# Four-layer modulated transformer with gated-delta, attention and mLSTM mixers

A Trainium2 kernel in Tile, and a series of changes to it. Each change is traced through the code, then its result is given.

The kernel runs four layers over 256 context and 256 latent tokens, each a mixer (`gdn`, `attention`, `mlstm`, `gdn`) followed by `mlp`. Dense products split each fp32 operand into a high and a low float32r part and accumulate three matmul passes in PSUM; ScalarE and VectorE evacuate them into tiles of the 32-slot tag `u` and the 8-slot tag `v`. Every layer has a 96-column modulation tile `self.mod[li]`, 48 columns per stream: layers 0 and 1 get it from TensorE through `proj_start` and `fill`, layers 2 and 3 from VectorE row products in `row_step`, paced by `proj` and completed by `row_until`. Tile orders engines and DMAs by the accesses it tracks, and grants the slots of each tag in code order.

## The inputs

The reference program's inputs, by name, type and shape:

~~~text
x: float32 [1, 256, 1024]
c: float32 [1, 1024]
ctx: float32 [1, 256, 1024]
c_ctx: float32 [1024]
w_mod: float32 [4, 1024, 6144]
b_mod: float32 [4, 6144]
ln_g: float32 [4, 2, 1024]
ln_b: float32 [4, 2, 1024]
w_in_a: float32 [2, 1024, 4128]
conv_a: float32 [2, 5, 3072]
a_log_a: float32 [2, 2, 8]
dt_bias_a: float32 [2, 2, 8]
norm_a: float32 [2, 128]
w_out_a: float32 [2, 1024, 1024]
w_in_b: float32 [1, 1024, 3072]
lam_b: float32 [1, 4, 64]
subln_b: float32 [1, 128]
w_out_b: float32 [1, 1024, 1024]
w_in_c: float32 [1, 1024, 3088]
gate_bias_c: float32 [1, 4, 4]
norm_c: float32 [1, 1024]
w_out_c: float32 [1, 1024, 1024]
w1: float32 [4, 1024, 4096]
w2: float32 [4, 4096, 1024]
~~~

## The kernel

This version passes the check below. Parts that the changes do not touch are left out, as marked.

~~~python
import math
from contextlib import ExitStack
import numpy as np
import concourse.bass as bass
import concourse.tile as tile
from concourse import mybir
from concourse._compat import with_exitstack
F32 = mybir.dt.float32
F32R = mybir.dt.float32r
I32 = mybir.dt.int32
AF = mybir.ActivationFunctionType
ALU = mybir.AluOpType
AX = mybir.AxisListType
P = 128
D = 1024
NT = 512
NS = 256
DEPTH = 4
ALPHA = (2.0 * DEPTH) ** 0.25
EPS = 1e-6
LN_EPS = 1e-5
LAM_INIT = 0.8 - 0.6 * math.exp(-0.3)
NEG = -1.0e30
LO, HI = slice(0, NT), slice(NT, 2 * NT)
CTX = slice(0, NS)
LAT = slice(NS, NT)
STREAM = (CTX, LAT)
BOTH = (0, 1)
WPRI = 300
NU, NV = 32, 8
WRAW, WHL, WM = 3, 2, 4
KEEP = 4
NFIRST, NSTART = 4, 5
STARTTAGS = "dddoo"
SSTEP = 1
START_ORDER = "W0 W1 W2 M0 C0 m1 U00 n1 W3 U10 C1 U20 U30 W4 U01 m2 n2 U11 C2 U21 U31 U40 U41 m3 n3 U02 C3 U12 U22 U32 U42 U03 U13 U23 U33 U43"
MODTAG = "oos"
AHEAD = 1
MODS = ((0, 2, 3, 4, 7, 8, 10, 12, 13, 14, 16, 20, 22, 23, 24, 25, 26, 27, 28), (8, 11, 12, 14, 16, 20, 21, 22, 24, 28))
LAG = 1
UPLAG = 1, 0
TV = 4, 4, 4
VT = "dddo"
AM = 0, 1, 1, 1, 1, 1, 0, 0, 1, 1, 1, 0
MM = 1, 0, 2, 2, 2, 1, 0
PREP = 6
AW, KW = "wm", "raw"
CPRI = 200
VPRI = 200
QPRI = 200
SY = (2, 2)
QKIN = 0, 0
QKW = (6, 0)
GJ = 31
XY = 0, 0, 0, 0
APRI = 200
STAGS = "sds"
RPRI = 100
NORM = 0, 1, 12, 0, 12, 20, 18
VADD = 1, 2, 3
HACT = 1,
RACT = 1,
TAGS = "dddo"
TURNS = ((0, 4), (0, 4)), ((4, 8), (0, 1)), ((4, 8), (1, 2)), ((4, 8), (2, 4))
PACE = (((1, 1, 1, 1, 1, 1, 2), (2,)), ((1, 1, 3, 0, 1, 1, 2), (2,)))
QW = 1
JOBS = ('K03 K10 K11 K12 K13 Z00 Q00 Q01 Q02 Z01 Q03 Q10 Q11 Q12 Z02 Z03 Z10 V00 Z11 Q13 Z12 Z13 V10 V01 V02 V03 V11 V12 V13', 'K03 K10 Z00 K11 Q00 Q01 Q10 Z01 Z10 Z11 K12 K13 Q11 V00 Z02 Z03 Q02 V01 Z12 V02 V03 Q12 V10 Q03 Z13 V11 V12 V13 Q13')
ORDER = ((0, 1, 2, 3), (1, 0, 3, 2))
ROWMOD = (2, 3)
ROWPACE = {0: 0.9, 1: 0.9, 2: 1.0}
ROWMIX = {1: 0.5, 2: 0.5}
OFF = {}
_n = 0
for _name, _w in (("b_mod", 4 * 48), ("ln_g", 64), ("ln_b", 64), ("conv", 240), ("norm_a", 2), ("a_log", 32),
                  ("dt_bias", 32), ("subln", 1), ("gate_bias", 16), ("norm_c", 8), ("c", 16)):
    OFF[_name] = _n
    _n += _w
NPAR = _n
COFF = {}
# ... lines 80 to 83 left out
NCONST = _n
QUAD = [(2 * d + b // 2, b % 2, d, b) for d in range(2) for b in range(4)]
def s32(n, s=32):
    return slice(s * n, s * n + s)
def c128(c):
    return slice(128 * c, 128 * c + 128)
def chain_of(*gens):
    for g in gens:
        yield from g
def span(streams):
    return slice(0, NT) if len(streams) == 2 else STREAM[streams[0]]
class Net:
    def __init__(self, ctx, tc, ins, out, layers, dbg):
        self.tc, self.nc, self.ins, self.out, self.dbg = tc, tc.nc, ins, out, dbg
        self.layers = layers
        mk = lambda name, bufs, **k: ctx.enter_context(tc.tile_pool(name=name, bufs=bufs, **k))
        self.const = mk("const", 1)
        self.small = mk("small", 2)
        self.wp = mk("wp", 3)
        self.up = mk("up", NU)
        self.dram = mk("dram", 2, space=bass.MemoryType.DRAM)
        self.psp = mk("psp", 1, space=bass.MemoryType.PSUM)
    def u(self, name, cols=1024):
        if cols <= NT:
            return self.up.tile([P, cols], F32, tag="v", name=name, bufs=NV)
        return self.up.tile([P, cols], F32, tag="u", name=name)
    def ps(self, name="psd", tag="d"):
        return self.psp.tile([P, NT], F32, tag=tag, name=name, bufs={"d": 3, "s": 3, "o": 2}[tag])
    def sm(self, name, n, bufs=2):
        return self.small.tile([P, n], F32, tag=name, name=name, bufs=bufs)
    def cst(self, name):
        return self.cons[:, COFF[name]:COFF[name] + 128]
    def par(self, name, i, n=1):
        return self.pars[:, OFF[name] + i:OFF[name] + i + n]
    def load(self, out, src):
        with self.tc.issue_after(self.asked) if self.asked is not None else ExitStack():
            return self.nc.sync.dma_start(out=out, in_=src).ins
    def wblock(self, src, keep=False, queue="sync", tag="raw"):
        nc = self.nc
        with self.tc.high_priority(offset=WPRI):
            raw = self.wp.tile([P, 1024], F32, tag=tag, name="raw", bufs={"raw": WRAW, "wm": WM}[tag])
            if queue == "sync":
                self.load(raw, src)
            else:
                getattr(nc, queue).dma_start(out=raw, in_=src)
            if keep:
                hi, lo = (self.u(n)[:, :].bitcast(F32R) for n in ("khi", "klo"))
            else:
                hi, lo = (self.wp.tile([P, 1024], F32R, tag=n, name=n, bufs=WHL)[:, :] for n in ("whi", "wlo"))
            nc.scalar.copy(hi, raw)
            nc.vector.tensor_tensor(out=lo, in0=raw, in1=hi.bitcast(F32), op=ALU.subtract)
        return hi, lo
    def dense(self, w, act, ps, streams=BOTH):
        nc = self.nc
        hi, lo = w
        c = span(streams)
        for k in range(8):
            rh, rl = act[k]
            s = c128(k)
            nc.tensor.matmul(ps[:, c], hi[:, s], rh[:, c], start=k == 0, stop=False)
            nc.tensor.matmul(ps[:, c], hi[:, s], rl[:, c], start=False, stop=False)
            self.mm = nc.tensor.matmul(ps[:, c], lo[:, s], rh[:, c], start=False, stop=k == 7).ins
    def proj(self, src, act, streams=BOTH, w=None):
        ps = self.ps()
        self.dense(w or self.wblock(src), act, ps, streams)
        self.tick()
        self.credit += self.pace
        while self.credit >= 1.0:
            self.credit -= 1.0
            self.row_step()
        return ps
    def heads(self, kind, j):
        w = self.ins["w_in_a"][j] if kind == 0 else self.ins[("", "w_qk_b", "w_qkog_c")[kind]]
        return [w[b] for b in ((8, 9, 10, 32, 11, 0), (0, 8, 1, 9, 2, 10), (0, 4, 1, 16, 5, 2))[kind]]
    def prepare_first(self, srcs, early=WHL):
        self.ahead = [self.wblock(s, keep=i >= early, tag=AW) for i, s in enumerate(srcs)]
    def proj_first(self, srcs, act, streams=BOTH):
        if self.start:
            return self.proj_start(srcs[:NSTART], act)
        ws = self.ahead
        pss = [self.ps(tag=t) for t in TAGS]
        def run(c, turns):
            for ks, bs in turns:
                for k in range(*ks):
                    for w, ps in list(zip(ws, pss))[slice(*bs)]:
                        yield from self.passes(w, act, ps, k, c)
        all_ = lambda g: [None for _ in g]
        if len(streams) == 2:
            fill = run(CTX, (((0, 8), (0, NFIRST)),))
            self.beside(self.norm, fill)
            all_(fill)
            all_(self.norm)
            self.chain = None
# ... lines 177 to 181 left out
    def passes(self, w, act, ps, k, c):
        for i, (lhs, rhs) in enumerate(((w[0], act[k][0]), (w[0], act[k][1]), (w[1], act[k][0]))):
            self.nc.tensor.matmul(ps[:, c], lhs[:, c128(k)], rhs[:, c], start=k == 0 and i == 0, stop=k == 7 and i == 2)
            yield
    def proj_start(self, srcs, act):
# ... lines 187 to 190 left out
        def fetch(q):
            ws = []
            for g in range(4):
                w = self.u("wm0") if q else self.wp.tile([P, 1024], F32, tag="wm", name="wm", bufs=WM)
                self.load(w, self.ins["w_mod"][li, q, g])
                ws.append(w)
            x = self.u("x0")
            r = self.load(x.rearrange("p (b t) -> p b t", b=2), self.ins["x"][:, 2 * q:2 * q + 2])
            if q == 3:
                self.asked = r
            parts.append((ws, x))
        def operand(q):
            self.mod_cols(li, mods[q], (q,))
            self.affine(li, None, li, 0, aff, 2 * q, 2)
            for s in BOTH:
                for _ in self.emit_h([parts[q][1].rearrange("p (b t) -> p b t", b=2)[:, :, STREAM[s]]], q, s, aff, act, step=SSTEP):
                    pass
        with self.tc.high_priority(offset=1000):
            fetch(0)
        for q in range(1, 4):
            fetch(q)
        ws = []
        pss = [self.ps(tag=t) for t in STARTTAGS]
        with self.tc.manual_schedule(engines={getattr(mybir.EngineType, e) for e in ("PE", "Activation", "DVE")}):
# ... lines 215 to 231 left out
    def split(self, src, hi, lo):
        self.nc.scalar.copy(hi, src)
        self.nc.vector.tensor_tensor(out=lo, in0=src, in1=hi.bitcast(F32), op=ALU.subtract)
    def new_act(self, nm, n=8):
        r = []
        for _ in range(n):
            t = self.u(nm)
            r.append((t[:, HI].bitcast(F32R), t[:, LO].bitcast(F32R)))
        return r
    def new_h(self):
        pairs = [tuple(self.u(n).bitcast(F32R) for n in ("hh", "hl")) for _ in range(4)]
        return [(hi[:, c], lo[:, c]) for hi, lo in pairs for c in (LO, HI)] + pairs
    def setup(self):
        nc = self.nc
        self.cons = self.const.tile([P, NCONST], F32, name="cons")
        self.pars = self.const.tile([P, NPAR], F32, name="pars")
# ... lines 248 to 253 left out
        self.sil = self.const.tile([P, 8, 38], F32, name="sil")
# ... lines 255 to 257 left out
        self.sel = self.const.tile([P, 8], F32, name="sel")
        nc.vector.tensor_reduce(out=self.sel, in_=self.cst("ident").rearrange("p (g x) -> p x g", g=4)[:, 0:8], op=ALU.add, axis=AX.X)
        self.onesd = self.const.tile([P, 128], F32, name="onesd")
        nc.vector.memset(self.onesd, 1.0 / D)
        self.bias = {}
        for v in (LN_EPS, EPS):
            self.bias[v] = self.const.tile([P, 1], F32, name=f"bias{len(self.bias)}")
            nc.vector.memset(self.bias[v], v)
        def scaled(name, src, f):
            t = self.const.tile([P, src.shape[1]], F32, name=name)
            nc.vector.tensor_scalar(out=t, in0=src, scalar1=f, scalar2=None, op0=ALU.mult)
            return t
# ... lines 270 to 285 left out
    def later(self, n, f, *a):
        self.lag.append([n, f, a])
    def tick(self):
        now = [e for e in self.lag if e[0] <= 1]
        self.lag = [[n - 1, f, a] for n, f, a in self.lag if n > 1]
        for _, f, a in now:
            f(*a)
    def flush(self):
        while self.lag:
            self.tick()
    def mod_chunk(self, li, q, u, n, ws, gs=range(4)):
        nc = self.nc
        if li not in self.mod:
            self.mod[li] = self.sm("mod", 96, 3)
        if u == 0 and gs[0] == 0:
            self.mps = self.ps("modps", self.mod_tag)
        for g in gs:
            for i in range(2):
                r = 32 * (2 * (g % 2) + i)
                nc.tensor.matmul(self.mps[r:r + 32, :], self.sil[:, 2 * g + i, 6 - 2 * u:38 - 2 * u],
                                 ws[g][:, 512 * i:512 * i + 512], start=u == 0 and g < 2, stop=u == n - 1 and g >= 2,
                                 tile_position=(0, r))
        if u == n - 1 and gs[-1] == 3:
            sb = self.u("modsb", NT)
            nc.scalar.copy(sb, self.mps)
            return sb
    def behind_mm(self, i):
        self.tc.add_manual_dep(i.ins, self.mm.name, mybir.DependencyInfo(mybir.DependencyClass.NoSync, mybir.DependencyReason.DATA),
                               reason="behind_mm")
    def row_setup(self):
        nc = self.nc
        self.silr = [self.u("silr") for _ in BOTH]
        for s in BOTH:
            x, t = self.silr[s], self.u("silt")
            self.behind_mm(nc.gpsimd.dma_start(out=x, in_=self.ins["c_rows"][s:s + 1].to_broadcast([P, D])))
            nc.scalar.activation(t, x, AF.Tanh, scale=0.5)
            nc.vector.scalar_tensor_tensor(out=x, in0=t, scalar=1.0, in1=x, op0=ALU.add, op1=ALU.mult)
    def row_load(self):
        if self.row_loads:
            li, b = self.row_loads.pop(0)
            w = self.wp.tile([P, D], F32, tag="wm", name="wrow", bufs=WM)
            self.behind_mm(self.nc.gpsimd.dma_start(out=w, in_=self.ins["w_mod_rows"][ROWMOD.index(li), b]))
            self.row_ws.append(w)
    def row_step(self, n=1):
        nc = self.nc
        for _ in range(n):
            if not self.rows:
                return
            if self.silr is None:
                self.row_setup()
                self.row_load()
                self.row_load()
            li, b, s, new, done = self.rows.pop(0)
            if li not in self.mod:
                self.mod[li] = self.sm("mod", 96, 3)
            if new:
                self.row_load()
                self.row_w = self.row_ws.pop(0)
            o = 48 * s + b
            out = self.up.tile([P, D], mybir.dt.bfloat16, tag="v", name="rowp", bufs=NV)
            nc.vector.scalar_tensor_tensor(out=out, in0=self.row_w, scalar=0.5, in1=self.silr[s], op0=ALU.mult, op1=ALU.mult,
                                           accum_out=self.mod[li][:, o:o + 1])
            if done:
                o = 48 * s + b - 7
                nc.vector.tensor_tensor(out=self.mod[li][:, o:o + 8], in0=self.mod[li][:, o:o + 8],
                                        in1=self.par("b_mod", li * 48 + b - 7, 8), op=ALU.add)
    def row_until(self, li, b):
        while self.rows and (self.rows[0][0] < li or self.rows[0][0] == li and self.rows[0][1] < b):
            self.row_step()
    def mod_cols(self, li, sb, qs):
# ... lines 356 to 360 left out
        for u, q in enumerate(qs):
# ... lines 362 to 364 left out
            for k in range(v):
                o, w = (8 * k + 2 * q, 2) if v == 2 else (4 * q, 4)
                nc.vector.tensor_tensor(out=m[:, :, o:o + w],
                                        in0=pt[:, 0:4 * n].rearrange("p (t x) -> p x t", t=4)[:, 2 * u:2 * u + 2, w * k:w * k + w],
                                        in1=bias[:, o:o + w].unsqueeze(1).to_broadcast([P, 2, w]), op=ALU.add)
    def mvec(self, li, s, j, b=0, n=8):
        o = 48 * s + 8 * j + b
        return self.mod[li][:, o:o + n]
    def affine(self, li, lnk, nli, j, ab=None, b0=0, n=8):
        nc = self.nc
        a, b = ab or (self.sm("affA", 16), self.sm("affB", 16))
        for s in (1,) if nli == self.layers[-1] and j >= 2 else BOTH:
            ss = slice(8 * s + b0, 8 * s + b0 + n)
            sh, sc = self.mvec(nli, s, j, b0, n), self.mvec(nli, s, j + 1, b0, n)
            if lnk is None:
                nc.vector.tensor_scalar(out=a[:, ss], in0=sc, scalar1=1.0, scalar2=None, op0=ALU.add)
                nc.vector.tensor_copy(b[:, ss], sh)
            else:
                o = (li * 2 + lnk) * 8
                nc.vector.scalar_tensor_tensor(out=a[:, ss], in0=sc, scalar=1.0, in1=self.lng[:, o:o + 8], op0=ALU.add, op1=ALU.mult)
                nc.vector.scalar_tensor_tensor(out=b[:, ss], in0=sc, scalar=1.0, in1=self.par("ln_b", o, 8), op0=ALU.add, op1=ALU.mult)
                nc.vector.tensor_tensor(out=b[:, ss], in0=b[:, ss], in1=sh, op=ALU.add)
        return a, b
    def emit_h(self, xs, p0, s, aff, act, r=None, step=2):
        nc = self.nc
        def low(t, hi, lo):
            for i in range(0, 2, step):
                e = slice(i, i + step)
                self.behind[1:] = [self.dve("tensor_tensor", out=lo[:, e], in0=t[:, e], in1=hi[:, e].bitcast(F32), op=ALU.subtract)]
        todo = None
        for p, x in enumerate(xs, p0):
            x = x.rearrange("p (b t) -> p b t", b=2) if len(x.shape) == 2 else x
            if r is not None:
                for i in range(0, 2, step):
                    self.dve("tensor_tensor", out=x[:, i:i + step], in0=x[:, i:i + step], in1=r.unsqueeze(1).to_broadcast([P, step, NS]), op=ALU.mult)
            hi, lo = (t.rearrange("p (b t) -> p b t", b=2)[:, :, STREAM[s]] for t in act[8 + p])
            t = self.u("hf", NT).rearrange("p (b t) -> p b t", b=2)
            for i in range(2):
                k = 8 * s + 2 * p + i
                A, B = (a[:, k:k + 1] for a in aff)
# ... lines 405 to 407 left out
                else:
                    self.dve("tensor_scalar", out=t[:, i], in0=x[:, i], scalar1=A, scalar2=B, op0=ALU.mult, op1=ALU.add)
            if todo:
                low(*todo)
            todo = t, hi, lo
            yield NORM[4]
        low(*todo)
    def load_res(self, first, streams):
        nc = self.nc
        self.xa = {}
        for s in streams:
            ts = [self.u("xa") for _ in range(2)]
            for i, t in enumerate(ts):
                src = self.ins["x"] if first else self.spill
                nc.gpsimd.dma_start(out=t.rearrange("p (b t) -> p b t", b=4), in_=src[:, 4 * i:4 * i + 4, STREAM[s]])
                if first:
                    nc.scalar.mul(t, t, ALPHA)
            self.xa[s] = ts
    def xs(self, s, b, n=1):
        return self.xa[s][b // 4][:, NS * (b % 4):NS * (b % 4 + n)]
    def residual(self, ps, li, j, b, s, acc=None):
        nc = self.nc
        x = self.xs(s, b)
        self.dve("scalar_tensor_tensor", out=x, in0=ps[:, STREAM[s]], scalar=self.mvec(li, s, j, b, 1), in1=x, op0=ALU.mult, op1=ALU.add)
        if acc is not None and 0 < b < 7:
            self.dve("tensor_tensor", out=acc, in0=self.xs(s, 0) if b == 1 else acc, in1=x, op=ALU.add)
    def layer_norm(self, li, lnk, s, acc, aff, act, spill=None, other=(), alone=False):
        nc = self.nc
        mu = self.ps("mu", "s")[:, CTX]
        yield NORM[0]
        nc.tensor.matmul(mu, self.onesd, acc, start=True, stop=False)
        yield NORM[1]
        nc.tensor.matmul(mu, self.onesd, self.xs(s, 7), start=False, stop=True)
        var = self.ps("var", "s")[:, CTX]
        blocks = lambda t, n: t.rearrange("p (b t) -> p b t", b=n)
        over = lambda t, n: t.unsqueeze(1).to_broadcast([P, n, NS])
        yield NORM[2]
        step = 1 if alone else 2
# ... lines 446 to 503 left out
    def dve(self, name, **k):
        with self.tc.issue_after(self.chain[0]) if self.chain else ExitStack():
            i = getattr(self.nc.vector, name)(**k).ins
        if self.chain is not None:
            self.chain[:] = [i]
        return i
    def beside(self, norm, fill):
        for n in norm:
            for _ in range(n):
                if next(fill, True):
                    return
    def out_norm(self, srcs, operand, li, gate, lnk, streams, aff, act, spill=None, ahead=()):
        last = range(8 - KEEP, 8) if len(streams) == 2 else ()
        acc = {s: self.u("acc", NS) for s in streams}
        for b in range(8 - len(last)):
            if not last and ahead and b == PREP:
                self.prepare_first(ahead, 0)
            ps = self.proj(srcs[b], operand, streams)
            for s in streams:
                self.residual(ps, li, gate, b, s, acc[s])
        if lnk == 0 and li % 3 != 1:
            self.tc.keep_in_program_order(self.nc.scalar.preload_act_table_set("natural_log_exp_and_others"))
        kept = [self.wblock(srcs[b], keep=True, tag=KW) for b in last]
        norm = lambda s, *other: self.layer_norm(li, lnk, s, acc[s], aff, act, spill, *other)
        if not last:
            for s in streams:
                with self.tc.manual_schedule(engines={mybir.EngineType.DVE, mybir.EngineType.Activation}):
                    for _ in norm(s, (), True):
                        pass
            return
        def half(s):
            for b, w in zip(last, kept):
                ps = self.ps()
                for k in range(8):
                    yield from self.passes(w, operand, ps, k, STREAM[s])
                with self.tc.high_priority(offset=RPRI):
                    self.residual(ps, li, gate, b, s, acc[s])
        self.region.enter_context(self.tc.manual_schedule(engines={mybir.EngineType.PE}))
        for _ in half(0):
            pass
        self.chain = []
        if ahead:
            self.prepare_first(ahead)
        first, fill = norm(0), half(1)
        self.beside(first, fill)
        for _ in fill:
            pass
        self.norm = norm(1, first)
# ... lines 552 to 562 left out
    def mlp(self, li, act, streams, aff, nact, spill, ahead):
# ... lines 564 to 566 left out
        def up(qt, f):
            if f == 0:
                us[qt] = self.new_act("u", 0)
            if qt == 0 and f == 0:
                first.extend(self.proj_first([self.ins["w1"][li, i] for i in range(8)], act, streams))
            ps = first.pop(0) if first else self.proj(self.ins["w1"][li, qt * 8 + f], act, streams)
            us[qt] += self.new_act("u", 1)
            hi, lo = us[qt][f]
            r = self.u("relu", NT)[:, cs]
            nc.scalar.activation(r, ps[:, cs], AF.Relu)
            nc.scalar.activation(r, r, AF.Square)
            self.split(r, hi[:, cs], lo[:, cs])
        first = []
        todo = [(qt, f) for qt in range(4) for f in range(8)]
        for qt in range(4):
            self.pace = ROWPACE.get(li, 0.0) if qt < 3 else 0.0
            n = 8 + (UPLAG[len(streams) - 1] if qt < 3 else 0)
            while todo and todo[0][0] * 8 + todo[0][1] < 8 * qt + n:
                up(*todo.pop(0))
            if qt == 3:
                self.row_until(li + 1, 48 if li + 1 == self.layers[-1] else 16)
                self.out_norm([self.ins["w2"][li, qt, b] for b in range(8)], us[qt], li, 5, 1, streams, aff(), nact, spill, ahead)
                break
            for b in range(8):
                ps = self.proj(self.ins["w2"][li, qt, b], us[qt], streams)
                for s in streams:
                    self.residual(ps, li, 5, b, s)
    def run(self):
        self.setup()
        L = self.layers
        act = self.new_h()
        self.start = L[:1]
        self.todo = [(li, q) for li in L if li not in ROWMOD for q in range(12)][4:]
        for li in ROWMOD:
            for b in range(48):
                ss = BOTH if li < L[-1] or b < 16 else (1,)
                self.rows += [(li, b, s, s == ss[0], b % 8 == 7) for s in ss]
        self.row_loads = [(li, b) for li in ROWMOD for b in range(48)]
        for n, li in enumerate(L):
            last = n == len(L) - 1
            need = not last
            kind, j = li % 3, li // 3
            streams = BOTH if need else (1,)
            self.mod_tag = MODTAG[kind]
            self.pace = ROWMIX.get(n, 0.0)
            o = self.mix(kind, j, li, act, need)
            self.pace = 0.0
            self.row_until(li + 1, 0)
            self.fill(len([c for c in self.todo if c[0] == li or need and c[0] == L[n + 1] and c[1] < 4]))
            self.fill(len(self.todo) % 4)
            self.flush()
            self.load_res(n == 0, streams)
# ... lines 619 to 624 left out
            if not last:
                nact = self.new_h()
                spill = self.dram.tile([P, 8, NT], F32, tag="spill", name="spill")
            self.mlp(li, act, streams, lambda: None if last else self.affine(li, 1, L[n + 1], 0), nact, spill,
                     () if last else self.heads(L[n + 1] % 3, L[n + 1] // 3)[:NFIRST])
            self.spill = spill
            act = nact
    def fill(self, n=1):
        for li, q in self.todo[:n]:
            self.tick()
            ws = []
            for g in range(4):
                ws.append(self.wp.tile([P, 1024], F32, tag="wm", name="wm", bufs=WM))
                self.load(ws[-1], self.ins["w_mod"][li, q, g])
            sb = self.mod_chunk(li, q, q % 4, 4, ws)
            if q % 4 == 3:
                self.later(1, self.mod_cols, li, sb, range(q - 3, q + 1))
        self.todo = self.todo[n:]
    def weave(self, n, dense, *gens):
        for f in dense:
            f()
            with self.tc.high_priority(offset=APRI):
                for _ in range(n):
# ... lines 648 to 653 left out
    def mix(self, kind, j, li, act, need):
        return getattr(self, ("gdn", "attention", "mlstm")[kind])(j, li, act, need)
# ... lines 656 to 671 left out
    def gdn_gates(self, j, ps, G):
# ... lines 673 to 712 left out
        drow = self.dram.tile([64, 128], F32, tag="gcd", name="gcd")
# ... lines 714 to 731 left out
        def silu():
            nc.scalar.activation(th, y, AF.Tanh)
            nc.vector.scalar_tensor_tensor(out=y, in0=th, scalar=1.0, in1=y, op0=ALU.add, op1=ALU.mult)
# ... lines 735 to 746 left out
    def gdn_compact(self, comp, bn, hf):
        cv = comp.rearrange("p (i m) -> p m i", i=32)
        for q, lo, d, b in QUAD:
            o = 16 * lo + 8 * hf
            self.nc.scalar.copy(cv[s32(q), o:o + 8, :], bn[d][hf][s32(b), :, s32(b)])
    def gdn_inverse(self, bn, comp, g):
# ... lines 753 to 755 left out
        G = self.u("G")
        nc.vector.transpose(out=G[0:64].rearrange("p (i j) -> p i j", i=32), in_=comp[0:64].rearrange("p (i m) -> p i m", i=32))
        nc.vector.transpose(out=G[64:128].rearrange("p (j i) -> p i j", i=32), in_=comp[64:128].rearrange("p (i m) -> p i m", i=32))
        W = self.u("W")
# ... lines 760 to 777 left out
        R = [r.rearrange("p (x m) -> p m x", x=32) for r in (R1, R2)]
# ... lines 779 to 822 left out
        H = (slice(0, 64), slice(64, 128))
# ... lines 824 to 855 left out
    def gdn_chain(self, g, G, st, chunks):
# ... lines 857 to 863 left out
        def decay(c):
            e = E[c] = self.gc_row(G, c, g)
            ev = e.rearrange("p (d h t) -> p d h t", d=2, h=4)
            for d in range(2):
                nc.gpsimd.affine_select(out=ev[:, d], in_=ev[:, d], pattern=[[0, 4], [1 - 2 * d, 128]], base=0,
                                        channel_multiplier=2 * d - 1, compare_op=ALU.is_ge, fill=NEG)
            for d in range(2):
                for h in range(4):
                    nc.scalar.activation(ev[:, d, h], ev[:, d, h], AF.Exp, bias=col("ngc", c, d, h))
# ... lines 873 to 878 left out
        for c in range(4):
# ... lines 880 to 893 left out
            if c in chunks:
                if QKIN[self.lastg]:
                    self.gdn_qk(g, st, c, E[c])
                else:
                    st["ed"][c] = self.dram.tile([P, 1024], F32, tag=f"ed{g}{c}", name="ed", bufs=1)
# ... lines 899 to 903 left out
    def gdn_qk(self, g, st, c, e):
# ... lines 905 to 912 left out
        st["qkm"][c] = self.dram.tile([P, 1024], F32, tag=f"qkm{g}{c}", name="qkm", bufs=1)
        nc.sync.dma_start(out=st["qkm"][c], in_=e)
    def gdn_qks(self, g, st, chunks):
        while len(st["qn"]) < 4:
            yield
        for c in chunks:
            while c not in st["ed"]:
                yield
            e = self.u("row")
            self.nc.gpsimd.dma_start(out=e, in_=st["ed"][c])
            self.gdn_qk(g, st, c, e)
            yield
    def gc_row(self, G, c, g, d=None, out=None):
        r0, n = (8 * (2 * c + g), 8) if d is None else (8 * (2 * c + g) + 4 * d, 4)
        e = self.u("row") if out is None else out
        self.nc.gpsimd.dma_start(out=e.rearrange("p (x t) -> p x t", x=n),
                                 in_=G["drow"][r0:r0 + n, :].unsqueeze(0).to_broadcast([P, n, 128]))
        return e
# ... lines 931 to 944 left out
    def gdn_scan(self, g, j, G, st, chunks):
# ... lines 946 to 950 left out
        for s in range(4):
# ... lines 952 to 960 left out
            if s == 0:
                X = [[vR(h, cc[d]) for h in range(4)] for d in range(2)]
            else:
# ... lines 964 to 970 left out
                X = [[xt[:, c128(4 * d + h)] for h in range(4)] for d in range(2)]
# ... lines 972 to 1027 left out
            S = Sn
# ... lines 1029 to 1031 left out
    def gdn_norm(self, sx, st, ms, o):
        nc = self.nc
        q8 = slice(8 * sx, 8 * sx + 8)
        nc.vector.scalar_tensor_tensor(out=ms[:, q8], in0=ms[:, q8], scalar=1.0 / 128.0, in1=st["qe"][:, q8], op0=ALU.mult, op1=ALU.add)
        rs = self.rsqrt_small(ms[:, q8], 8, "orn")
        for i in range(8):
            nc.scalar.mul(o[:, c128(i)], o[:, c128(i)], rs[:, i:i + 1])
        st["on"][sx] = o
        yield
# ... lines 1041 to 1056 left out
    def gdn(self, j, li, act, need):
# ... lines 1058 to 1063 left out
        G = {}
# ... lines 1065 to 1067 left out
        def k_job(g, i):
            st = sts[g]
            ps = pre.pop((8, i), None) if g == 0 else None
            ps = ps or self.proj(src[j, 8 + 4 * g + i], act)
            t = self.u("kq")
            st["kq"].append(t)
            self.conv_silu(j, 8 + 4 * g + i, ps, t[:, LO], BOTH)
            self.later(2, self.norms, t[:, LO], (0, 1, 2, 3), st["ss"], i, 1.0, EPS)
            self.later(2, st["kn"].append, i)
# ... lines 1077 to 1086 left out
        def v_job(g, i):
            st = sts[g]
            t = self.u("kv")
            st["kv"].append(t)
            ps = self.proj(src[j, 16 + 4 * g + i], act)
            v = self.conv_silu(j, 16 + 4 * g + i, ps, None, BOTH)
            self.later(2, natural, t, st, i, v)
# ... lines 1094 to 1103 left out
        def z_job(g, i):
# ... lines 1105 to 1110 left out
            if i % 2:
                t = self.dram.tile([P, 2, NT], F32, tag=f"z{g}{i}", name="z", bufs=1)
                nc.sync.dma_start(out=t[:, :, cs], in_=self.zt.rearrange("p (i t) -> p i t", i=2)[:, :, cs])
                sts[g]["zd"].append(t)
        def z_load(g):
            for t in sts[g]["zd"]:
                z = self.u("z")
                nc.gpsimd.dma_start(out=z.rearrange("p (i t) -> p i t", i=2)[:, :, cs], in_=t[:, :, cs])
                sts[g]["z"].append(z)
            yield
# ... lines 1121 to 1123 left out
        def prep(g):
            while len(sts[g]["kn"]) < 4 or QKIN[self.lastg] and len(sts[g]["qn"]) < 4:
                yield
            self.gdn_prep(g, G, sts[g])
            yield
# ... lines 1129 to 1179 left out
    def rope_evac(self, ps, out, rope, scale):
        nc = self.nc
        nc.scalar.mul(out[:, CTX], ps[:, CTX], scale)
        sw = self.u("sw", NS)
        nc.vector.stream_shuffle(sw, ps[:, LAT], [(k + 16) % 32 for k in range(32)])
        nc.vector.scalar_tensor_tensor(out=out[:, LAT], in0=ps[:, LAT], scalar=scale, in1=rope[:, 0:NS], op0=ALU.mult, op1=ALU.mult)
        nc.vector.scalar_tensor_tensor(out=sw, in0=sw, scalar=scale, in1=rope[:, NS:2 * NS], op0=ALU.mult, op1=ALU.mult)
        nc.vector.tensor_tensor(out=out[:, LAT], in0=out[:, LAT], in1=sw, op=ALU.add)
# ... lines 1188 to 1257 left out
    def attention(self, j, li, act, need):
        nc = self.nc
        rope = self.u("rope", NT)
        nc.gpsimd.dma_start(out=rope, in_=self.ins["rope"])
        lam = self.u("lam", NS)
        nc.gpsimd.dma_start(out=lam, in_=self.ins["lam"].to_broadcast([P, NS]))
        lt, ls, nlam = self.sm("lamt", 64, 1), self.sm("lams", 2, 1), self.sm("nlam", 1, 1)
        for i in range(2):
# ... lines 1266 to 1274 left out
        def p_job(h, i):
            ps = first[2 * h + i] if 2 * h + i < NFIRST else self.proj(src[8 * i + h], act)
            if i == 0:
                qk[h] = self.u("qk")
            self.rope_evac(ps, qk[h][:, HI if i else LO], rope, 1.0 if i else 64.0 ** -0.5)
        def v_job(g):
            return self.v_block(self.ins["w_v_b"][g], act, lambda t, ps: nc.scalar.copy(vals[t][:, 512 * g:512 * g + 512], ps))
        def s_job(h):
            for sc[h] in self.att_scores(qk.pop(h), nlam):
                yield
        def t_job(h):
            if h % 4 == 0:
                om[h // 4] = [], self.sm("ams", 16)
            os, ms = om[h // 4]
            if h % 2 == 0:
                self.onat = self.u("onat")
            os.append(self.onat[:, 512 * (h % 2):512 * (h % 2) + 512])
            yield from self.att_values(h, sc.pop(h), vals, os[-1], ms)
        step = lambda g: lambda: next(g, None)
        P_ = lambda h: [lambda: p_job(h, 0), lambda: p_job(h, 1)] if h >= NFIRST // 2 else []
        V_ = lambda g: [step(v)] * 4 if (v := v_job(g)) else []
        M_ = lambda n: [lambda: self.fill(1)] * n
        for h in range(NFIRST // 2):
            for i in range(2):
                p_job(h, i)
        m = iter(AM)
        self.weave(2, V_(0) + P_(2) + M_(next(m)), s_job(0))
        for h in range(1, 5):
            self.weave(2, P_(h + 2) + M_(next(m)), s_job(h), t_job(h - 1))
        self.weave(2, P_(7) + M_(next(m)), s_job(5), self.att_finish(*om[0], out))
        self.weave(2, V_(1) + M_(next(m)), s_job(6))
        self.weave(2, M_(next(m)), s_job(7), t_job(4))
        for h in (5, 6, 7):
            self.weave(2, M_(next(m)), t_job(h))
        self.weave(2, M_(next(m)), self.att_finish(*om[1], out))
        return out
    def mlstm_gates(self, ps, G):
# ... lines 1312 to 1320 left out
        nc.vector.tensor_tensor(out=gn.rearrange("p (t r) -> p t r", t=4), in0=src[:, :, 0:16],
                                in1=self.par("gate_bias", 0, 16).unsqueeze(1).to_broadcast([P, 4, 16]), op=ALU.add)
        gv = gn.rearrange("p (t d w h) -> p t d w h", t=4, d=2, w=2)
        v3 = lambda x: x.rearrange("p (d t h) -> p d t h", d=2, t=4)
# ... lines 1325 to 1360 left out
        drow = self.dram.tile([4, 2, 512], F32, tag="mdr", name="mdr")
# ... lines 1362 to 1373 left out
    def mlstm_weights(self, h, q, k, G):
        nc = self.nc
        R = G["R"]
# ... lines 1377 to 1380 left out
        W = []
# ... lines 1382 to 1448 left out
    def mlstm(self, j, li, act, need):
# ... lines 1450 to 1456 left out
        for t in range(4):
            nc.gpsimd.memset(va[t][:, :, 256:257], 1.0)
        def p_job(h, i):
            ps = pre.pop((h, i), None) or self.proj(src[4 * i + h], act)
            if i == 0:
                qk[h] = self.u("qk")
                nc.scalar.mul(qk[h][:, LO], ps, 128.0 ** -0.5)
            else:
                nc.scalar.copy(qk[h][:, HI], ps)
        def o_job(h, vb):
            ps = self.proj(src[8 + 2 * h + vb], act)
            if vb == 0:
                th[h] = self.u("mth")
            nc.scalar.activation(th[h][:, HI if vb else LO], ps, AF.Tanh, scale=0.5)
        def w_job(h):
            for W[h] in self.mlstm_weights(h, qk[h][:, LO], qk[h][:, HI], G):
                yield
        def t_job(h):
            hm[h] = self.u("hs"), self.sm("mms", 4, 4)
            yield from self.mlstm_values(h, W.pop(h), va, G, *hm[h])
        def f_job(h):
            yield from self.mlstm_finish(h, *hm[h], th.pop(h), out)
        def v_job(g):
            return self.v_block(self.ins["w_v_c"][g], act, lambda t, ps: nc.scalar.copy(
                va[t][:, 2 * g:2 * g + 2, 0:256], ps.rearrange("p (h v) -> p h v", h=2)))
        step = lambda g: lambda: next(g, None)
        P_ = lambda *hi: [lambda h=h, i=i: p_job(h, i) for h, i in hi]
        V_ = lambda g: [step(v)] * 4 if (v := v_job(g)) else []
        O_ = lambda *hs: [lambda h=h, vb=vb: o_job(h, vb) for h in hs for vb in range(2)]
        M_ = lambda n: [lambda: self.fill(1)] * n
        for h, i in ((0, 0), (0, 1), (1, 0), (1, 1), (2, 0))[:NFIRST - 1]:
            p_job(h, i)
        rest = ((0, 0), (0, 1), (1, 0), (1, 1), (2, 0))[NFIRST - 1:]
        m = [M_(n) for n in MM]
        self.weave(1, P_(*rest) + V_(0) + m[0], gates)
        self.weave(1, V_(1) + m[1], w_job(0))
        self.weave(1, P_((2, 1), (3, 0)) + m[2], w_job(1), t_job(0))
        self.weave(1, P_((3, 1)) + O_(0) + m[3], w_job(2), t_job(1))
        self.weave(1, O_(1, 2) + m[4], w_job(3), f_job(0), t_job(2))
# ... lines 1496 to 1498 left out
@with_exitstack
def kernel_body(ctx: ExitStack, tc: tile.TileContext, ins, out, layers=(0, 1, 2, 3), dbg=None, cls=Net):
    cls(ctx, tc, ins, out, layers, dbg).run()
def _cols(a):
    return np.ascontiguousarray(a.reshape(-1, P).T)
def _rep(a):
    return np.broadcast_to(a.reshape(1, -1), (P, a.size))
def _blocks(w):
    k, m = w.shape
    a = w.reshape(k // 1024, 8, P, m // P, P)
    return np.ascontiguousarray(a.transpose(3, 0, 2, 1, 4)).reshape(m // P, k // 1024, P, 1024)
def _moving(w):
    k, m = w.shape
    a = w.reshape(4, 2, P, m // 512, 512)
    return np.ascontiguousarray(a.transpose(3, 0, 2, 1, 4)).reshape(m // 512, 4, P, 1024)
def _consts():
    c = np.zeros((P, NCONST), np.float32)
# ... lines 1516 to 1529 left out
    sign = np.where((d % 32) < 16, -1.0, 1.0).astype(np.float32)[:, None]
    return c, np.concatenate([np.cos(ang).astype(np.float32), np.sin(ang).astype(np.float32) * sign], 1)
def prepare(x, c, ctx, c_ctx, w_mod, b_mod, ln_g, ln_b, w_in_a, conv_a, a_log_a, dt_bias_a, norm_a, w_out_a,
            w_in_b, lam_b, subln_b, w_out_b, w_in_c, gate_bias_c, norm_c, w_out_c, w1, w2):
    f = {}
    tok = np.concatenate([ctx[0], x[0]], 0)
    f["x"] = np.ascontiguousarray(tok.T.reshape(8, P, NT).transpose(1, 0, 2))
    wm = w_mod.reshape(DEPTH, 4, 2, P, 12, 512)
    wq = np.concatenate([w_mod[:, :, 0:1024].reshape(DEPTH, 4, 2, P, 4, 256), w_mod[:, :, 1024:2048].reshape(DEPTH, 4, 2, P, 4, 256)], 5)
    f["w_mod"] = np.concatenate([wq, wm[:, :, :, :, 4:]], 4).transpose(0, 4, 1, 3, 2, 5).reshape(DEPTH, 12, 4, P, 1024)[:ROWMOD[0]]
    f["w_mod_rows"] = np.stack([w_mod[li].T.reshape(48, P, D) for li in ROWMOD])
    f["c_rows"] = np.stack([c_ctx, c[0]])
    p = np.zeros((P, NPAR), np.float32)
    put = lambda n, a: p.__setitem__((slice(None), slice(OFF[n], OFF[n] + a.shape[1])), a)
    put("b_mod", _cols(b_mod))
    put("ln_g", _cols(ln_g))
    put("ln_b", _cols(ln_b))
    put("conv", np.ascontiguousarray(conv_a.reshape(2, 5, 24, P).transpose(3, 0, 2, 1)).reshape(P, 240))
    put("norm_a", _cols(norm_a))
    put("a_log", _rep(a_log_a))
    put("dt_bias", _rep(dt_bias_a))
    put("subln", _cols(subln_b))
    f["lam"] = lam_b.reshape(1, NS)
    put("gate_bias", _rep(gate_bias_c))
    put("norm_c", _cols(norm_c))
    put("c", np.ascontiguousarray(np.stack([c_ctx, c[0]]).reshape(2, 8, P).transpose(2, 1, 0)).reshape(P, 16))
    f["params"] = p
    f["consts"], f["rope"] = _consts()
    ga = np.zeros((2, 1024, P), np.float32)
    ga[:, :, :32] = w_in_a[:, :, 4096:4128]
    f["w_in_a"] = np.stack([_blocks(np.concatenate([w_in_a[j, :, :4096], ga[j]], 1))[:, 0] for j in range(2)])
    f["w_qk_b"] = _blocks(w_in_b[0, :, :2048])[:, 0]
    f["w_v_b"] = _moving(w_in_b[0, :, 2048:])
    gc = np.zeros((1024, P), np.float32)
    gc[:, :16] = w_in_c[0, :, 3072:3088]
    f["w_qkog_c"] = _blocks(np.concatenate([w_in_c[0, :, :1024], w_in_c[0, :, 2048:3072], gc], 1))[:, 0]
    f["w_v_c"] = _moving(w_in_c[0, :, 1024:2048])
    f["w_out_a"] = np.stack([_blocks(w_out_a[j])[:, 0] for j in range(2)])
    f["w_out_b"] = _blocks(w_out_b[0])[None, :, 0]
    f["w_out_c"] = _blocks(w_out_c[0])[None, :, 0]
    f["w1"] = np.stack([_blocks(w1[i])[:, 0] for i in range(DEPTH)])
    f["w2"] = np.stack([_blocks(w2[i]).transpose(1, 0, 2, 3) for i in range(DEPTH)])
    return f
def kernel(**inputs):
    import concourse.bacc as _bacc
    from concourse.bass_utils import run_bass_kernel_spmd as _run
    arrays = prepare(**{k: np.asarray(v) for k, v in inputs.items()})
    nc = _bacc.Bacc("TRN2", target_bir_lowering=False, num_devices=1)
    ins, feed = {}, {}
    for name, a in arrays.items():
        a = np.ascontiguousarray(a)
        feed[f"in_{name}_dram"] = a
        ins[name] = nc.dram_tensor(f"in_{name}_dram", a.shape, mybir.dt.from_np(a.dtype), kind="ExternalInput").ap()
    out = nc.dram_tensor("out_0_dram", (P, 8, NS), F32, kind="ExternalOutput").ap()
# ... lines 1584 to 1586 left out
    y = r.results[0]["out_0_dram"]
    return np.ascontiguousarray(y.transpose(1, 0, 2).reshape(D, NS).T).reshape(1, NS, D)
~~~

## The check

Each version is built for the chip and then run in the instruction-level simulator with its race detector on. The run must end, and the outputs must be finite and agree with the reference within bounds. A version can fail by a data race (a PSUM bank conflict among them), a semaphore race, a deadlock, NaN or inf, wrong values, a read of memory that it has not written, or a refusal by the build. The simulator fills memory that was never written with NaN and refuses most reads of bytes that still belong to an earlier tile. Tile gives a tile its slot at its first write; tiles of one tag take their slots in the order in which the code first writes them, while other ready work may be reordered; a deadlock over slots is found when the kernel is built.

## Change 1, to the kernel above

~~~diff
--- before.py
+++ after.py
@@ -67,7 +67,7 @@
 JOBS = ('K03 K10 K11 K12 K13 Z00 Q00 Q01 Q02 Z01 Q03 Q10 Q11 Q12 Z02 Z03 Z10 V00 Z11 Q13 Z12 Z13 V10 V01 V02 V03 V11 V12 V13', 'K03 K10 Z00 K11 Q00 Q01 Q10 Z01 Z10 Z11 K12 K13 Q11 V00 Z02 Z03 Q02 V01 Z12 V02 V03 Q12 V10 Q03 Z13 V11 V12 V13 Q13')
 ORDER = ((0, 1, 2, 3), (1, 0, 3, 2))
 ROWMOD = (2, 3)
-ROWPACE = {0: 0.9, 1: 0.9, 2: 1.0}
+ROWPACE = {0: 0.8, 1: 0.8, 2: 0.8}
 ROWMIX = {1: 0.5, 2: 0.5}
 OFF = {}
 _n = 0
@@ -373,7 +373,7 @@
     def affine(self, li, lnk, nli, j, ab=None, b0=0, n=8):
         nc = self.nc
         a, b = ab or (self.sm("affA", 16), self.sm("affB", 16))
-        for s in (1,) if nli == self.layers[-1] and j >= 2 else BOTH:
+        for s in BOTH:
             ss = slice(8 * s + b0, 8 * s + b0 + n)
             sh, sc = self.mvec(nli, s, j, b0, n), self.mvec(nli, s, j + 1, b0, n)
             if lnk is None:
~~~

The change lowers every `ROWPACE` rate to 0.8 and makes `affine` compute its scale and shift for both streams in every call, the last layer's included. Two things are to be checked: whether `row_until` still emits every row before its column of `self.mod` is read at the lower pace, and whether every column that `mvec` hands to `affine` for stream 0 has been written.

Layers 2 and 3 are written by `row_step` alone, since `self.todo` takes `for li in L if li not in ROWMOD`. `row_until` loops on `self.rows` up to its bound, whatever the pace has left. For layer 3 the bound is 48, and the call stands before `aff()` is evaluated. The lower pace therefore loses no row that is in the list.

The list holds `ss = BOTH if li < L[-1] or b < 16 else (1,)`. With `o = 48 * s + b`, stream 0 of the last layer gets columns 0 to 15 only; 16 to 47 have no writer. Groups 0 and 1 serve the next mix, group 5 is the gate in `mlp`, and the pair ahead of the MLP is groups 3 and 4. The call for that pair, which the removed `j >= 2` test held to stream 1, now reads columns 24 to 39 of stream 0.

Tag `mod` has three slots, so the fourth layer's tile takes a slot that an earlier layer's tile held. Those columns are still the earlier tile's bytes, and the simulator refuses the read. A chip would only fill stream-0 coefficients that a layer with `streams` of `(1,)` does not use.

Verdict: it reads memory that it has not written, or goes out of bounds.

Result: the version read memory that it had not written, or went out of bounds.

~~~text
RuntimeError: Attempt to read data for sbuf tensor mod_15225 (id: 1807) accessed memory that's potentially conflicting with
  - mod_179 (line 113, id: 60)
~~~

## Change 2, to the kernel above

~~~diff
--- before.py
+++ after.py
@@ -67,7 +67,7 @@
 JOBS = ('K03 K10 K11 K12 K13 Z00 Q00 Q01 Q02 Z01 Q03 Q10 Q11 Q12 Z02 Z03 Z10 V00 Z11 Q13 Z12 Z13 V10 V01 V02 V03 V11 V12 V13', 'K03 K10 Z00 K11 Q00 Q01 Q10 Z01 Z10 Z11 K12 K13 Q11 V00 Z02 Z03 Q02 V01 Z12 V02 V03 Q12 V10 Q03 Z13 V11 V12 V13 Q13')
 ORDER = ((0, 1, 2, 3), (1, 0, 3, 2))
 ROWMOD = (2, 3)
-ROWPACE = {0: 0.9, 1: 0.9, 2: 1.0}
+ROWPACE = {0: 0.8, 1: 0.8, 2: 0.8}
 ROWMIX = {1: 0.5, 2: 0.5}
 OFF = {}
 _n = 0
@@ -142,7 +142,7 @@
             s = c128(k)
             nc.tensor.matmul(ps[:, c], hi[:, s], rh[:, c], start=k == 0, stop=False)
             nc.tensor.matmul(ps[:, c], hi[:, s], rl[:, c], start=False, stop=False)
-            self.mm = nc.tensor.matmul(ps[:, c], lo[:, s], rh[:, c], start=False, stop=k == 7).ins
+            nc.tensor.matmul(ps[:, c], lo[:, s], rh[:, c], start=False, stop=k == 7)
     def proj(self, src, act, streams=BOTH, w=None):
         ps = self.ps()
         self.dense(w or self.wblock(src), act, ps, streams)
@@ -309,22 +309,19 @@
             sb = self.u("modsb", NT)
             nc.scalar.copy(sb, self.mps)
             return sb
-    def behind_mm(self, i):
-        self.tc.add_manual_dep(i.ins, self.mm.name, mybir.DependencyInfo(mybir.DependencyClass.NoSync, mybir.DependencyReason.DATA),
-                               reason="behind_mm")
     def row_setup(self):
         nc = self.nc
         self.silr = [self.u("silr") for _ in BOTH]
         for s in BOTH:
             x, t = self.silr[s], self.u("silt")
-            self.behind_mm(nc.gpsimd.dma_start(out=x, in_=self.ins["c_rows"][s:s + 1].to_broadcast([P, D])))
+            nc.gpsimd.dma_start(out=x, in_=self.ins["c_rows"][s:s + 1].to_broadcast([P, D]))
             nc.scalar.activation(t, x, AF.Tanh, scale=0.5)
             nc.vector.scalar_tensor_tensor(out=x, in0=t, scalar=1.0, in1=x, op0=ALU.add, op1=ALU.mult)
     def row_load(self):
         if self.row_loads:
             li, b = self.row_loads.pop(0)
             w = self.wp.tile([P, D], F32, tag="wm", name="wrow", bufs=WM)
-            self.behind_mm(self.nc.gpsimd.dma_start(out=w, in_=self.ins["w_mod_rows"][ROWMOD.index(li), b]))
+            self.nc.gpsimd.dma_start(out=w, in_=self.ins["w_mod_rows"][ROWMOD.index(li), b])
             self.row_ws.append(w)
     def row_step(self, n=1):
         nc = self.nc
~~~

The change removes `behind_mm`, `self.mm` and the ordering edges they gave the row DMAs, and lowers every `ROWPACE` rate to 0.8. Two things are to be checked: whether the dependencies Tile tracks on `silr` and `wrow` alone order each DMA against its readers and the slot's earlier users, and whether the `wm` and `u` slots can be granted without a cycle when those DMAs may issue earlier.

The removed edge was `DependencyClass.NoSync` towards `self.mm`, a matmul that shares no bytes with the row DMAs. In `row_setup` the DMA writes `x`, then `activation` and `scalar_tensor_tensor` read it. Each `wrow` has one DMA writer and one or two `scalar_tensor_tensor` readers. Tile records these accesses and makes the reader wait for the DMA's semaphore; the Trainium skill's page on DMA says the full increment means that the data has landed. A slot's next DMA waits for the old tile's release, which depends on all its accessors. Data order rests on nothing removed.

At a `row_load` at most two tiles wait in `self.row_ws`, and every row of the old `self.row_w` is already emitted. With the new tile that makes at most three with readers to come, against `WM` of 4, and a `fill` tile in the fourth slot is freed by its own two matmuls. A slot wait of a `row_load` points only to earlier code. `rowp` is never read, so it frees after its own write.

`row_until(li + 1, 48 ...)` in layer 2's `mlp` empties `self.rows` at any pace. Both `silr` tiles thus have their last reader before the last `mix`, which keeps all 32 `u` slots. Removing edges adds no wait, and slots are still granted in code order, so no cycle can form.

Verdict: it passes the check.

Result: the version passed the check.

## Change 3, to the kernel above

~~~diff
--- before.py
+++ after.py
@@ -67,7 +67,7 @@
 JOBS = ('K03 K10 K11 K12 K13 Z00 Q00 Q01 Q02 Z01 Q03 Q10 Q11 Q12 Z02 Z03 Z10 V00 Z11 Q13 Z12 Z13 V10 V01 V02 V03 V11 V12 V13', 'K03 K10 Z00 K11 Q00 Q01 Q10 Z01 Z10 Z11 K12 K13 Q11 V00 Z02 Z03 Q02 V01 Z12 V02 V03 Q12 V10 Q03 Z13 V11 V12 V13 Q13')
 ORDER = ((0, 1, 2, 3), (1, 0, 3, 2))
 ROWMOD = (2, 3)
-ROWPACE = {0: 0.9, 1: 0.9, 2: 1.0}
+ROWPACE = {0: 0.8, 1: 0.8, 2: 0.8}
 ROWMIX = {1: 0.5, 2: 0.5}
 OFF = {}
 _n = 0
~~~

The change lowers the `ROWPACE` rates to 0.8, so `proj` emits fewer `row_step` calls during each `mlp` but the last and more are left to `row_until`. Two things are to be checked: whether `row_until` emits every remaining row before `affine` or `residual` reads its `self.mod` column, and whether the longer run of `row_step` calls gets its `wrow` and `rowp` slots without a cycle through `behind_mm`.

`self.rows` holds 96 rows for layer 2 and 32 + 32 for layer 3. The pace decides only how many `proj` pops; `row_until` loops until the head of the list passes its bound. In layer 1's `mlp`, `row_until(2, 16)` finishes columns 0 to 15 of both streams before the argument `aff()` is evaluated. After layer 2's `mix`, `self.row_until(li + 1, 0)` empties that layer, ahead of the residuals. In layer 2's `mlp` the bound 48 empties layer 3. Bounds 16 and 48 are multiples of 8, so each group's `done` bias add is included.

In the longer run, `self.mm` is a matmul already emitted by `dense`, so each `behind_mm` edge points back to code that reads no row tile. A `row_load` finds two tiles in `self.row_ws` and an old `self.row_w` whose readers are all emitted: three with the new one, in four `wm` slots. `rowp` is written and never read, so its `v` slot returns after its own instruction.

The rows still end before the last `mix`, so `silr` holds no `u` slot there. Every wait of the row path leads to earlier code, and nothing closes a circle.

Verdict: it passes the check.

Result: the version passed the check.
